# A change to a kernel

A Trainium2 kernel in raw Bass. Each change is traced through the code before it is run; then its result is given, and at the end why.

## The inputs

From the reference program:

~~~python
D_MODEL = 1024
BATCH = 1
SEQ = 512
DEPTH = 2
DEC_BATCH = 8
DEC_SEQ = 1
PAST_LEN = 4096
PAGE_SIZE = 128
D_MIX = 2 * D_MODEL
CONV_WIDTH = 4
CHUNK = 64
NORM_EPS = 1e-6
SSD_WIDTH = D_MIX // 2
SSD_HEAD_DIM = 64
SSD_HEADS = SSD_WIDTH // SSD_HEAD_DIM
SSD_GROUPS = 2
SSD_HPG = SSD_HEADS // SSD_GROUPS
SSD_STATE = 128
SSD_CONV_DIM = SSD_WIDTH + 2 * SSD_GROUPS * SSD_STATE
RET_WIDTH = D_MIX // 4
RET_HEADS = 4
RET_HEAD_DIM = RET_WIDTH // RET_HEADS
ROPE_BASE = 10000.0
LRU_WIDTH = D_MIX // 4
LRU_BLOCKS = 8
LRU_BLOCK_DIM = LRU_WIDTH // LRU_BLOCKS
LRU_C = 8.0
IN_WIDTH = SSD_WIDTH + SSD_CONV_DIM + SSD_HEADS + 4 * RET_WIDTH + 2 * LRU_WIDTH
PEER_KEYS = 128
PEER_EXPERTS = PEER_KEYS * PEER_KEYS
PEER_HEADS = 8
PEER_TOPK = 16
PEER_QUERY_DIM = 256
PEER_HALF = PEER_QUERY_DIM // 2
PEER_TOKEN_BLOCK = 256
kernel_name = 'hymba_ssd_retnet_rglru_peer_step'
~~~

The reference program's inputs, by name, type and shape:

~~~text
x_prompt: float32 [1, 512, 1024]
x_sample: float32 [8, 1, 1024]
state_ssd: float32 [2, 8, 16, 128, 64]
state_ssd_conv: float32 [2, 8, 3, 1536]
state_ret: float32 [2, 8, 4, 128, 128]
state_lru: float32 [2, 8, 512]
state_lru_conv: float32 [2, 8, 3, 512]
norm1_w: float32 [2, 1024]
w_in: float32 [2, 1024, 5648]
ssd_conv_w: float32 [2, 4, 1536]
ssd_conv_b: float32 [2, 1536]
ssd_dt_bias: float32 [2, 16]
ssd_a_log: float32 [2, 16]
ssd_d: float32 [2, 16]
ssd_norm_w: float32 [2, 1024]
lru_conv_w: float32 [2, 4, 512]
lru_conv_b: float32 [2, 512]
lru_wa: float32 [2, 8, 64, 64]
lru_ba: float32 [2, 512]
lru_wi: float32 [2, 8, 64, 64]
lru_bi: float32 [2, 512]
lru_lambda: float32 [2, 512]
w_out: float32 [2, 2048, 1024]
norm2_w: float32 [2, 1024]
peer_wq: float32 [2, 1024, 2048]
peer_keys: float32 [2, 8, 2, 128, 128]
peer_u: float32 [2, 16384, 1024]
peer_v: float32 [2, 16384, 1024]
final_norm_w: float32 [1024]
~~~

## The kernel

This version passes the check below. Parts that the changes do not touch are left out, as marked.

~~~python
from contextlib import ExitStack
import numpy as np
import concourse.bass as bass
from concourse import mybir
F32 = mybir.dt.float32
U32 = mybir.dt.uint32
ACT = mybir.ActivationFunctionType
ALU = mybir.AluOpType
AX = mybir.AxisListType
DEPTH, D, SEQ, NS = 2, 1024, 512, 8
T = SEQ + NS
HALF = T // 2
PAST = 4096
EPS = 1e-6
KT = D // 128
H_SSD, P_SSD, N_SSD = 16, 64, 128
H_RET, D_RET = 4, 128
KEYS, H_PEER, TOPK = 128, 8, 16
HC = 2 * H_PEER
SLOTS = H_PEER * TOPK
CH = 128
NCH = SEQ // CH
XBC, XR, KV, Q, Z, G, GATE = 0, 12, 16, 24, 28, 36, 40
NT = 44
Y_SSD, Y_RET, MIX = 16, 24, 28
UNITS = NT + 16 + 16
# ... lines 27 to 39 stand in the diff
CHEAD = 16
# ... lines 41 to 47 stand in the diff
            return ctx.enter_context(nc.sbuf_tensor(name, shape, F32))
        def sem(name):
            return ctx.enter_context(nc.semaphore(name))
        xT = sb("xT", [128, KT, T])
        hT = sb("hT", [128, KT, T])
        ring = sb("ring", [128, RING, 8, 128])
        C = sb("C", [128, NCST])
        mask = ctx.enter_context(nc.sbuf_tensor("mask", [128, 2, 128], mybir.dt.bfloat16))
# ... lines 56 to 67 left out
        PN = NT * T
        AN = PN + 11360
        AR = sb("AR", [128, AN])
        P = AR[:, 0:PN].rearrange("p (i t) -> p i t", t=T)
        top = [PN]
        def take(shape):
            n = int(np.prod(shape))
            ap = AR[:, top[0]:top[0] + n]
            top[0] += n
            assert top[0] <= AN, (top[0], AN)
            if len(shape) == 2:
                ap = ap.rearrange("p (a b) -> p a b", b=shape[1])
            if len(shape) == 3:
                ap = ap.rearrange("p (a b c) -> p a b c", b=shape[1], c=shape[2])
            return ap
# ... lines 83 to 95 left out
        S = take((H_SSD, P_SSD))
        Sr = take((H_RET, D_RET))
        top[0] = PN
# ... lines 99 to 103 left out
        top[0] = PN
# ... lines 105 to 112 left out
        R_CUM, R_NCUM, R_DT, R_TE = range(4)
        def row(i):
            return (rows_kept[0:H_SSD, i, :] if i < 4 else rows_tmp[0:H_SSD, i - 4, :])
# ... lines 116 to 128 stand in the diff
        i_f = take((HC, TOPK))
        c_top = take((H_PEER, TOPK))
        sel = take((H_PEER, TOPK)).bitcast(U32)
# ... lines 132 to 149 stand in the diff
        def halves(bank):
            return PS[:, bank:bank + 2, 0:HALF]
        def two(ap):
            return ap.rearrange("p (h t) -> p h t", h=2)
        def hs(i):
            return slice(i * HALF, (i + 1) * HALF)
        ld_x, ld_small, ld_keys = sem("ld_x"), sem("ld_small"), sem("ld_keys")
        ld_w = [sem(f"ld_w{i}") for i in range(RING)]
        w_free, pj, pj_free = sem("w_free"), sem("pj"), sem("pj_free")
# ... lines 159 to 161 left out
        conv, act_x, mixin = sem("conv"), sem("act_x"), sem("mixin")
        rot_p, rot_x = sem("rot_p"), sem("rot_x")
# ... lines 164 to 168 left out
        ck_seg, ck_exp, ck_m = sem("ck_seg"), sem("ck_exp"), sem("ck_m")
        ck_y, ck_yr, ck_ye = sem("ck_y"), sem("ck_yr"), sem("ck_ye")
        ck_st, ck_S, st_p = sem("ck_st"), sem("ck_S"), sem("st_p")
        s_t, s_tk = sem("s_t"), sem("s_tk")
        s_rm, s_bc, s_new = sem("s_rm"), sem("s_bc"), sem("s_new")
        s_y, s_ye = sem("s_y"), sem("s_ye")
        ld_s, st_s = ([sem(f"{n}_s{i}") for i in range(RING)] for n in ("ld", "st"))
        yn_y, yn_sq, yn_ss, yn_rt, yn_m = (sem(f"yn_{n}") for n in ("y", "sq", "ss", "rt", "m"))
        yn_g = sem("yn_g")
        lr_p, lr_a, lr_t = sem("lr_p"), sem("lr_a"), sem("lr_t")
# ... lines 179 to 193 stand in the diff
        def apart(eng):
            eng.sem_inc(passed, 1)
        class Order:
            def __init__(self, eng, s):
                self.eng, self.s, self.n, self.settled = eng, s, 0, 0
            def restart(self):
                assert self.settled == self.n
                apart(self.eng)
                self.eng.sem_clear(self.s)
                self.n = self.settled = 0
            def mark(self, ins):
                ins.then_inc(self.s, 1)
                self.n += 1
            def settle(self):
                self.eng.wait_ge(self.s, self.n)
                self.settled = self.n
# ... lines 210 to 231 stand in the diff
                        load_unit(g, s)
                for g in range(G_OUT + 1):
                    for s in range(RING):
                        if g == 0:
                            sp.wait_ge(w_free, freed + NT + s + 1)
                        elif g % 2:
                            sp.wait_ge(w_half, l * KT + (g // 2) * RING + s + 1)
                        else:
                            sp.wait_ge(pj, tiles + (g // 2 - 1) * RING + s + 1)
                        load_unit(G_IN + g, s)
                with sp.Fori(1, 4) as g:
# ... lines 243 to 292 stand in the diff
                pool.wait_ge(act_x, 16 * l + 16 + 1)
                pool.wait_ge(rot_x, 8 * l + 8 + 1)
                pool.wait_ge(dt_r, l + 1)
                apart(pool)
                with pool.Fori(0, NS // RING) as i:
                    for b in range(RING):
                        pool.wait_ge(st_s[b], 32 * (l * (NS // RING) + i) + 1)
# ... lines 300 to 322 left out
                pool.wait_ge(x_mid, KT * l + KT)
                apart(pool)
# ... lines 325 to 335 stand in the diff
        def _(pe):
            mm = pe.matmul
            def sums(src, bank, done, base):
                for k in range(KT):
                    pe.wait_ge(done, base + k + 1)
                    for h in range(2):
                        last = mm(PS[:, bank + h, 0:HALF], ones, src[:, k, hs(h)], start=(k == 0), stop=(k == KT - 1))
                return last
            def unit(l, g, s, b, k0, k1, src, first=True, final=True, normed=None):
                pe.wait_ge(ld_w[s], (l * (UNITS // RING) + g) * 16 + 16)
                for h in range(2):
                    for k in range(8):
                        if normed is not None and h == 0:
                            pe.wait_ge(n_h, normed + k + 1)
                        last = mm(PS[:, 2 * b + h, 0:HALF], ring[:, s, k, :], src[:, k0 + k, hs(h)],
# ... lines 351 to 357 stand in the diff
                pe.wait_ge(pj_free, tile0 + 1)
                for h in range(2):
                    for k in range(KT):
                        if h == 0:
                            pe.wait_ge(n_h, 2 * l * KT + k + 1)
                        last = mm(PS[0:H_SSD, 6 + h, 0:HALF], wd[:, k, :], hT[:, k, hs(h)], start=(k == 0), stop=(k == KT - 1))
# ... lines 364 to 506 left out
                with pe.Fori(0, 2) as g:
# ... lines 508 to 513 left out
                    for s in range(RING):
                        unit(l, NT // RING + 2 * g + 1, s, s, MIX + 8, None, P, first=False).then_inc(pj, 1)
                pe.wait_ge(pj_free, tile0 + NT + 1 + 5 + 2)
                sums(hT, 0, n_sq, (2 * l + 1) * KT).then_inc(n_ss, 1)
                with pe.Fori(0, 4) as g:
# ... lines 519 to 616 stand in the diff
                    act.wait_ge(pj, tile0 + g * RING + s + 2)
                    own.then(A(two(P[:, g * RING + s, :]), halves(2 * (s % 2)), func))
                    act.sem_inc(pj_free, 1)
                    act.sem_inc(w_free, 1)
                    act.sem_inc(done, 1)
# ... lines 622 to 705 left out
                A(two(rs), halves(4), ACT.Sqrt, bias=eps[:, 0:1], scale=1.0 / D).then_inc(yn_rt, 1)
                act.wait_ge(lr_a, 8 * l + 8)
                for i in range(4):
                    A(la[:, i, :], hT[:, i, :], ACT.Exp, scale=c8[:, 4, i:i + 1]).then_inc(lr_t, 1)
                    A(lt[:, i, :], hT[:, i, :], ACT.Tanh, scale=c8[:, 5, i:i + 1]).then_inc(lr_t, 1)
                act.wait_ge(lr_t, 9 * l + 8)
# ... lines 712 to 718 stand in the diff
                with act.Fori(0, 4) as g:
                    own.restart()
                    for s in range(RING):
                        act.wait_ge(pj, tile0 + NT + 9 + g * RING + s + 1)
                        own.then(A(two(qT[:, g * RING + s, :]), halves(2 * (s % 2)), ACT.Copy))
# ... lines 724 to 796 stand in the diff
        def _(dve):
            own = Order(dve, v_seq)
            ts, tt, stt = dve.tensor_scalar, dve.tensor_tensor, dve.scalar_tensor_tensor
            def norm(m, w_col):
                dve.wait_ge(n_rt, m + 1)
                own.then(dve.reciprocal(rs, rs))
                for k in range(KT):
                    stt(hT[:, k, :], xT[:, k, :], w_col[:, k:k + 1], rs, ALU.mult, ALU.mult).then_inc(n_h, 1)
            def log1p_of(e, s, w, acc):
# ... lines 806 to 812 left out
                own.then(stt(acc, acc, 1.0, s, ALU.add, ALU.mult))
            dve.memset(eps[:, :], EPS).then_inc(dt_q, 1)
# ... lines 815 to 821 stand in the diff
                norm(2 * l, col[:, C_N1:C_N1 + 8])
                dve.wait_ge(small_out, l + 1)
# ... lines 824 to 991 left out
                with dve.Fori(0, 2) as g:
                    own.restart()
                    for m in range(RING):
                        dve.wait_ge(pj, tile0 + NT + 1 + g * RING + m + 1)
                        X = two(xT[:, g * RING + m, :])
                        own.then(tt(X, X, halves(2 * m), ALU.add))
                        dve.sem_inc(x_mid, 1)
# ... lines 999 to 1092 stand in the diff
    import concourse.bacc as _bacc
    from concourse.bass_utils import run_bass_kernel_spmd as _run
    i = {k: np.ascontiguousarray(v) for k, v in inputs.items()}
# ... lines 1096 to 1098 left out
    ins = {"x": stream.reshape(T, KT, 128).transpose(2, 1, 0)}
# ... lines 1100 to 1104 left out
    units = lambda a: a.reshape(DEPTH, -1, 8, 128, a.shape[2] // 128, 128).transpose(0, 4, 1, 3, 2, 5).reshape(DEPTH, -1, 128, 8, 128)
    out_units = units(i["w_out"]).reshape(DEPTH, 2, 4, 2, 128, 8, 128).swapaxes(2, 3).reshape(DEPTH, 16, 128, 8, 128)
# ... lines 1107 to 1114 stand in the diff
        feat(i["norm1_w"]), feat(i["norm2_w"]),
        convw.reshape(DEPTH, 4, 16, 128).transpose(0, 3, 2, 1).reshape(DEPTH, 128, 64), feat(convb),
# ... lines 1117 to 1119 left out
    cbuf = np.concatenate([i["state_ssd_conv"], i["state_lru_conv"]], axis=3)
# ... lines 1121 to 1142 left out
    cst = np.concatenate([np.cos(ang), np.sin(ang), perm, np.eye(128), mask, dm, gam, te,
                          np.tile(np.arange(128.0)[None], (128, 1)), np.ones((128, 128))], axis=1).astype(np.float32)
    ins["cst"] = np.concatenate([cst, i["final_norm_w"].reshape(KT, 128).T], axis=1)
    outs = {"y": (128, KT, T), "o_ssd_p": (DEPTH, 128, 1024), "o_ret_p": (DEPTH, 128, 512), "o_tail": (DEPTH, 128, 16, 3),
            "o_cbuf": (DEPTH, 128, 16, 3, NS), "o_lru": (DEPTH, 128, 4, 1 + NS),
            "o_ssd_s": (DEPTH, NS, 128, 1024), "o_ret_s": (DEPTH, NS, 128, 512)}
# ... lines 1149 to 1156 stand in the diff
    y = r["y"].transpose(2, 1, 0).reshape(T, D)
    tail = r["o_tail"].transpose(0, 3, 2, 1).reshape(DEPTH, 1, 3, 2048)
# ... lines 1159 to 1167 left out
~~~

## The check

Each version is built for the chip and then run in the instruction-level simulator with its race detector on. The run must end, and the outputs must be finite and agree with the reference within bounds. A version can fail by a data race, a semaphore race, a deadlock, NaN or inf, wrong values, a read of memory that it has not written, or a refusal by the build. The simulator fills memory that was never written with NaN and refuses most reads of bytes that still belong to an earlier tile.

## Change 1, to the kernel above

~~~diff
--- before.py
+++ after.py
@@ -27,13 +27,14 @@
 RING = 4
 TILES_L = 1 + NT + 8 + 16
 TT = T // 5
-NB, BT = 13, T // 13
-QUADS = BT // 4
-GRP = 4
-NG = KEYS // GRP
-EARLY = NG // 2
-TILE_PAIR = 2 * (BT // 4)
-AB = BT
+NBLK = T // TT
+NBUF = 8
+GRP = 2
+NG = SLOTS // GRP
+EXPERTS = KEYS * KEYS
+ND = 4
+STEPS = 73
+EXP_AT = 90
 C_N1, C_N2, C_CW, C_CB, C_D, C_NW, C_BA, C_BI, C_LAM, NCOL = 0, 8, 16, 80, 96, 104, 112, 116, 120, 124
 K_COS, K_SIN, K_PERM, K_ID, K_MASK, K_DM, K_GAM, K_TE, K_IOTA, K_ONE, K_FW, NCST = np.cumsum(
     [0, T, T, 128, 128, 128, 4 * CH, 4 * CH, 4, 128, 128, 8]).tolist()
@@ -41,7 +42,7 @@
 GAMMA_CH = [float((1.0 - 2.0 ** (-5 - h)) ** CH) for h in range(H_RET)]
 GAMMA = [float(1.0 - 2.0 ** (-5 - h)) for h in range(H_RET)]
 SCALE = D_RET ** -0.5
-def decoder_step(nc, x, w, wdt, keys, u_tab, v_tab, cols, heads, cbuf, h0, wblk, s_ssd, s_ret, cst, gates, early,
+def decoder_step(nc, x, w, wdt, keys, uv_tab, cols, heads, cbuf, h0, wblk, s_ssd, s_ret, cst,
                  y, o_ssd_p, o_ret_p, o_tail, o_cbuf, o_lru, o_ssd_s, o_ret_s):
     with ExitStack() as ctx:
         def sb(name, shape):
@@ -116,13 +117,8 @@
         top[0] = PN + T
         rr, la, lt = (take((4, T)) for _ in range(3))
         top[0] = 0
-        U = [take((8, GRP * 128)) for _ in range(2)]
-        gh = take((2, T))
-        gijT = take((3, T))
-        PEER = top[0]
         qT = take((HC, T))
         kT = take((HC, KEYS))
-        qs = take((HC, TT))
         s_sb = take((HC, KEYS))
         s_top = take((HC, TOPK))
         i_u = take((HC, TOPK)).bitcast(U32)
@@ -132,18 +128,19 @@
         j_u = take((2, SLOTS)).bitcast(U32)
         j_f = take((2, SLOTS))
         gsum = take((2, H_PEER))
-        gij = take((3, SLOTS))
-        oh = take((SLOTS, TOPK))
+        pick = take((2, SLOTS))
+        gate = [take((SLOTS,)) for _ in range(2)]
+        idx = [take((SLOTS,)).bitcast(U32) for _ in range(2)]
         cand = take((H_PEER, TOPK * TOPK))
-        top[0] = PEER
-        stage = [take((KEYS, BT)) for _ in range(2)]
-        Ah = take((AB, 128))
-        Bh = take((AB, 128))
-        top[0] = PEER
-        V = [take((GRP, D)) for _ in range(2)]
-        gt = [take((NB, GRP * BT)) for _ in range(2)]
-        W = [take((GRP, T)) for _ in range(2)]
-        ga = [take((GRP, T)) for _ in range(2)]
+        oh = cand.rearrange("p h (k j) -> p (h k) j", j=TOPK)
+        hx = [take((D,)) for _ in range(2)]
+        y_tok = take((D,))
+        dg = [take((TT,)) for _ in range(ND)]
+        dots = take((SLOTS,))
+        act_d = take((SLOTS,))
+        cf = take((SLOTS,))
+        row_buf = [take((2, D)) for _ in range(NBUF - 2)]
+        row_buf += [ring[:, 2 * i:2 * i + 2, :, :].rearrange("p a b c -> p a (b c)") for i in range(2)]
         PS = ctx.enter_context(nc.psum_tensor("PS", [128, 8, 512], F32))
         ident, ones = C[:, K_ID:K_ID + 128], C[:, K_ONE:K_ONE + 128]
         iota = C[:, K_IOTA:K_IOTA + 128]
@@ -179,15 +176,12 @@
         lr_q, lr_r, lr_h = sem("lr_q"), sem("lr_r"), sem("lr_h")
         states_out, small_out = sem("states_out"), sem("small_out")
         x_mid, st_small = sem("x_mid"), sem("st_small")
-        q_in, q_cp, q_s, q_sc = sem("q_in"), sem("q_cp"), sem("q_s"), sem("q_sc")
-        q_sm, q_ex, q_g = sem("q_sm"), sem("q_ex"), sem("q_g")
-        q_tp, q_tr = sem("q_tp"), sem("q_tr")
-        q_free = sem("q_free")
-        g_ab, g_mm, g_cp = sem("g_ab"), sem("g_mm"), sem("g_cp")
-        g_out = [sem("g_out0"), sem("g_out1")]
-        ld_u, ld_v, ld_g = ([sem(f"ld_{n}{i}") for i in range(2)] for n in "uvg")
-        m_h, m_gelu, m_w, m_y, m_acc = (sem(f"m_{n}") for n in ("h", "gelu", "w", "y", "acc"))
-        a_out, ld_a = [sem("a_out0"), sem("a_out1")], [sem("ld_a0"), sem("ld_a1")]
+        q_in, q_s, q_sc = sem("q_in"), sem("q_s"), sem("q_sc")
+        q_sm, q_ex, q_idx = sem("q_sm"), sem("q_ex"), sem("q_idx")
+        x_tp, x_cp = sem("x_tp"), sem("x_cp")
+        ld_row = [sem(f"ld_row{i}") for i in range(NBUF)]
+        e_dot, e_act, e_cf, e_dg, e_mm = (sem(f"e_{n}") for n in ("dot", "act", "cf", "dg", "mm"))
+        y_cp, y_tp, m_acc = sem("y_cp"), sem("y_tp"), sem("m_acc")
         st_y = sem("st_y")
         passed = sem("passed")
         v_seq, a_seq = sem("v_seq"), sem("a_seq")
@@ -210,22 +204,21 @@
             def then(self, ins):
                 self.mark(ins)
                 self.settle()
-        H0, W0, Y0, GE0, ACC0, G0 = 2 * GRP, 2 * GRP, 2 * KT, 2, KT, AB // 4
         block = ctx.enter_context(nc.Block())
         @block.sync
         def _(sp):
             sp.dma_start(xT[:, :, :], x).then_inc(ld_x, 16)
             sp.dma_start(C[:, :], cst).then_inc(ld_x, 16)
-            for s, n in ((w_free, RING), (pj_free, 2), (m_h, H0), (m_w, W0), (m_y, Y0), (m_gelu, GE0), (m_acc, ACC0),
-                         (g_mm, G0), (g_cp, 2)):
+            for s, n in ((w_free, RING), (pj_free, 2)):
                 sp.sem_inc(s, n)
-            for s in (small_out, states_out, ck_seg, ck_S, ck_ye, ck_st, ck_m, s_new, s_ye, s_bc, act_x, rot_x, q_s, q_sc, q_g, q_tp, q_tr,
-                      *st_s, *g_out, *a_out):
+            for s in (small_out, states_out, ck_seg, ck_S, ck_ye, ck_st, ck_m, s_new, s_ye, s_bc, act_x, rot_x, *st_s):
                 sp.sem_inc(s, 1)
-            with sp.Fori(0, DEPTH) as l:
+            for l in range(DEPTH):
                 def load_unit(g, s):
                     sp.dma_start(ring[:, s, :, :], w[l, g * RING + s]).then_inc(ld_w[s], 16)
                 G_IN, G_OUT, freed, tiles = NT // RING, 4, (NT + 16) * l, l * TILES_L + NT + 1
+                if l > 0:
+                    sp.wait_ge(e_mm, l * NBLK * SLOTS)
                 with sp.Fori(0, G_IN) as g:
                     for s in range(RING):
                         sp.wait_ge(w_free, freed + g * RING + s + 1)
@@ -243,50 +236,15 @@
                     for s in range(RING):
                         sp.wait_ge(w_free, freed + NT + g * RING + s + 1)
                         load_unit(g + G_IN + G_OUT, s)
-                def load_u(j, n, b):
-                    sp.wait_ge(m_h, n * GRP + H0 - GRP)
-                    sp.dma_start(U[b], u_tab[l, j]).then_inc(ld_u[b], 16)
-                def load_gates_v(j, n, b):
-                    sp.wait_ge(m_w, n * GRP + W0 - GRP)
-                    sp.dma_start(gt[b], gates[:, :, bass.ds(j * GRP * BT, GRP * BT)].rearrange("n p c -> p n c")).then_inc(ld_g[b], 16)
-                    sp.wait_ge(m_y, n * KT + Y0 - KT)
-                    sp.dma_start(V[b], v_tab[l, j]).then_inc(ld_v[b], 16)
-                n0 = l * NG
-                load_u(0, n0, 0)
-                load_u(1, n0 + 1, 1)
-                with sp.Fori(0, EARLY // 2) as i:
-                    for b in range(2):
-                        for e in range(GRP):
-                            sp.wait_ge(m_gelu, (n0 + i * 2 + b) * GRP + e + 1 + GE0)
-                            sp.dma_start(early[i * 2 + b, :, e * T:(e + 1) * T], gh[:, e % 2, :]).then_inc(a_out[e % 2], 16)
-                        load_u(i * 2 + b + 2, n0 + i * 2 + b + 2, b)
-                sp.wait_ge(g_out[0], 16 * 7 * (l + 1) + 1)
-                apart(sp)
-                sp.wait_ge(g_out[1], 16 * 6 * (l + 1) + 1)
-                apart(sp)
-                with sp.Fori(0, (NG - EARLY) // 2 - 1) as i:
-                    for b in range(2):
-                        load_gates_v(i * 2 + b + EARLY, n0 + i * 2 + b, b)
-                        load_u(i * 2 + b + EARLY + 2, n0 + i * 2 + b + EARLY + 2, b)
-                for b in range(2):
-                    load_gates_v(NG - 2 + b, n0 + NG - EARLY - 2 + b, b)
-                for b in range(2):
-                    sp.wait_ge(a_out[b], 16 * 2 * EARLY * (l + 1) + 1)
-                    apart(sp)
-                with sp.Fori(0, EARLY // 2) as i:
-                    for b in range(2):
-                        n = n0 + NG - EARLY + i * 2 + b
-                        sp.wait_ge(m_w, n * GRP + W0 - GRP)
-                        sp.dma_start(ga[b].rearrange("p e t -> p (e t)"), early[i * 2 + b]).then_inc(ld_a[b], 16)
-                        load_gates_v(i * 2 + b, n, b)
             sp.wait_ge(n_h, KT * (2 * DEPTH + 1))
             sp.dma_start(y, hT[:, :, :]).then_inc(st_y, 16)
             sp.wait_ge(st_y, 16)
         @block.gpsimd
         def _(pool):
-            with pool.Fori(0, DEPTH) as l:
-                pool.wait_ge(m_acc, l * NG * KT + ACC0)
-                apart(pool)
+            for l in range(DEPTH):
+                if l > 0:
+                    pool.wait_ge(m_acc, 2 * NBLK * l)
+                    apart(pool)
                 for dst, src in ((col[:, :], cols[l]), (head[:, :], heads[l]), (cb[:, :, :, :], cbuf[l]),
                                  (lru0[:, :, :], h0[l]), (blk[:, :, :], wblk[l]), (wd[:, :, :], wdt[l])):
                     pool.dma_start(dst, src).then_inc(ld_small, 16)
@@ -325,11 +283,18 @@
                 pool.dma_start(kT, keys[l]).then_inc(ld_keys, 16)
                 pool.wait_ge(st_small, 48 * l + 48)
                 pool.sem_inc(small_out, 1)
-                pool.wait_ge(q_in, HC * l + HC)
-                apart(pool)
-                with pool.Fori(1, 5) as t:
-                    pool.wait_ge(q_s, l * 5 + t + 1)
-                    pool.tensor_copy(qs, qT.rearrange("p h (t c) -> p h t c", c=TT)[:, :, t, :]).then_inc(q_cp, 1)
+                for t in range(NBLK):
+                    n = l * NBLK + t
+                    pool.wait_ge(q_idx, n + 1)
+                    for s in range(SLOTS):
+                        b, g = s % NBUF, n * SLOTS + s
+                        if g >= NBUF:
+                            pool.wait_ge(e_mm, g - NBUF + 1)
+                        elif s < 2:
+                            pool.wait_ge(w_free, (l + 1) * (NT + 16) + RING)
+                        pool.indirect_dma_start(
+                            row_buf[b][0:TT].rearrange("p a d -> p (a d)"), None,
+                            uv_tab, bass.IndirectOffsetOnAxis(idx[t % 2][0:TT, s:s + 1], 0)).then_inc(ld_row[b], 16)
             pool.wait_ge(st_p, 32 * DEPTH)
             pool.wait_ge(st_small, 48 * DEPTH)
         @block.tensor
@@ -351,7 +316,7 @@
                                   start=(first and k == 0), stop=(final and k == 7), skip_group_check=True)
                 return last
             pe.wait_ge(ld_x, 32)
-            with pe.Fori(0, DEPTH) as l:
+            for l in range(DEPTH):
                 tile0 = l * TILES_L
                 sums(hT, 0, n_sq, 2 * l * KT).then_inc(n_ss, 1)
                 pe.wait_ge(ld_small, 96 * l + 96)
@@ -519,98 +484,66 @@
                     for s in range(RING):
                         pe.wait_ge(pj_free, tile0 + NT + 9 + g * RING + s + 1)
                         unit(l, NT // RING + 4 + g, s, s % 2, 0, 8, hT, normed=(2 * l + 1) * KT if s == 0 else None).then_inc(pj, 1)
-                def scores(n, transposed):
-                    pe.wait_ge(q_cp, n + 1)
-                    pe.wait_ge(q_sc, n + 1)
-                    pe.wait_ge(q_tr, transposed + 1)
+                def scores(t):
+                    n = l * NBLK + t
+                    pe.wait_ge(q_sc, n)
                     for j in range(HC):
-                        last = mm(PS[0:TT, 4 + j // 4, (j % 4) * KEYS:(j % 4 + 1) * KEYS], qs[:, j, :], kT[:, j, :], start=True, stop=True)
+                        last = mm(PS[0:TT, 4 + j // 4, (j % 4) * KEYS:(j % 4 + 1) * KEYS], qT[:, j, t * TT:(t + 1) * TT], kT[:, j, :],
+                                  start=True, stop=True)
                     last.then_inc(q_s, 1)
-                def product(n, b, e):
-                    pe.wait_ge(m_gelu, n * GRP + e + GE0 - 1)
-                    for h in range(2):
-                        for k in range(KT):
-                            last = mm(PS[:, 2 * (e % 2) + h, 0:HALF], U[b][:, k, e * 128:(e + 1) * 128],
-                                      hT[:, k, hs(h)], start=(k == 0), stop=(k == KT - 1))
-                    last.then_inc(m_h, 1)
-                def products(n, b, loads):
-                    pe.wait_ge(ld_u[b], 16 * loads)
-                    for e in range(GRP):
-                        product(n, b, e)
-                def choice(t, more):
-                    n = l * 5 + t
-                    products(l * NG + t * 2, 0, l * (NG // 2) + t + 1)
-                    if more:
-                        scores(n + 1, n)
-                    products(l * NG + t * 2 + 1, 1, l * (NG // 2) + t + 1)
-                    pe.wait_ge(q_g, n + 1 + 1)
-                    if more:
-                        pe.wait_ge(q_sc, n + 2 + 1)
-                    for j in range(3):
-                        last = pe.transpose(PS[:, 4, j * TT:(j + 1) * TT], gij[0:TT, j, :], C[0:TT, K_ID:K_ID + TT])
-                    last.then_inc(q_tp, 1)
+                def token_rows(t):
+                    n = l * NBLK + t
+                    if n > 0:
+                        pe.wait_ge(m_acc, 2 * max(n - 1, 0))
+                    for k in range(KT):
+                        last = pe.transpose(PS[0:TT, 2 + k // 4, (k % 4) * 128:(k % 4 + 1) * 128], hT[:, k, t * TT:(t + 1) * TT], ident)
+                    last.then_inc(x_tp, 1)
+                def feature_rows(t):
+                    n = l * NBLK + t
+                    pe.wait_ge(y_cp, n + 1)
+                    if t < NBLK - 1:
+                        pe.wait_ge(x_cp, n + 2)
+                    for k in range(KT):
+                        last = pe.transpose(PS[:, 2 + k // 4, (k % 4) * TT:(k % 4 + 1) * TT], y_tok[0:TT, k * 128:(k + 1) * 128], C[0:TT, K_ID:K_ID + TT])
+                    last.then_inc(y_tp, 1)
                 pe.wait_ge(ld_keys, 16 * l + 16)
+                pe.wait_ge(q_in, HC * l + HC)
                 pe.wait_ge(pj_free, tile0 + TILES_L + 2)
-                scores(l * 5, l * 5)
-                with pe.Fori(0, 4) as t:
-                    choice(t, True)
-                choice(4, False)
-                def gate_quad(n, q):
-                    pe.wait_ge(g_cp, n + q + 1)
-                    pe.wait_ge(g_ab, (n + q) * 8 + 8)
-                    for r in range(4):
-                        s = (4 * q + r) % AB
-                        last = mm(PS[:, 5 + q % 2, r * KEYS:(r + 1) * KEYS], Bh[:, s, :], Ah[:, s, :], start=True, stop=True)
-                    last.then_inc(g_mm, 1)
-                with pe.Fori(0, NB // 4) as i:
-                    for b in range(2):
-                        pe.wait_ge(ld_u[b], 16 * (l * (NG // 2) + i + 6))
-                        for e in range(GRP):
-                            product(l * NG + i * 2 + 10 + b, b, e)
-                            for q in range(e * TILE_PAIR // GRP, (e + 1) * TILE_PAIR // GRP):
-                                gate_quad(l * NB * QUADS + (i * 2 + b) * TILE_PAIR, q)
-                for q in range(QUADS):
-                    gate_quad(l * NB * QUADS + (NB - 1) * QUADS, q)
-                pe.wait_ge(g_cp, NB * QUADS * (l + 1) + 2)
-                def results(n, b, loads):
-                    pe.wait_ge(ld_v[b], 16 * loads)
-                    pe.wait_ge(m_w, n * GRP + GRP + W0)
-                    for d in range(KT):
-                        pe.wait_ge(m_acc, n * KT + d + ACC0 - 1)
+                scores(0)
+                token_rows(0)
+                for t in range(NBLK):
+                    if t < NBLK - 1:
+                        scores(t + 1)
+                    if t > 0:
+                        feature_rows(t - 1)
+                    if t < NBLK - 1:
+                        token_rows(t + 1)
+                    for s in range(SLOTS):
+                        g = (l * NBLK + t) * SLOTS + s
+                        pe.wait_ge(e_dg, g + 1)
                         for h in range(2):
-                            for e in range(GRP):
-                                last = mm(PS[:, 4 + 2 * (d % 2) + h, 0:HALF], V[b][:, e, d * 128:(d + 1) * 128],
-                                          W[b][:, e, hs(h)], start=(e == 0), stop=(e == GRP - 1))
-                        last.then_inc(m_y, 1)
-                u0, v0, ld0 = l * NG + EARLY, l * NG, l * (NG // 2)
-                LATE = NG - EARLY
-                products(u0, 0, ld0 + EARLY // 2 + 1)
-                with pe.Fori(0, LATE // 2 - 1) as i:
-                    products(u0 + i * 2 + 1, 1, ld0 + EARLY // 2 + i + 1)
-                    results(v0 + i * 2, 0, ld0 + i + 1)
-                    products(u0 + i * 2 + 2, 0, ld0 + EARLY // 2 + i + 2)
-                    results(v0 + i * 2 + 1, 1, ld0 + i + 1)
-                products(u0 + LATE - 1, 1, ld0 + NG // 2)
-                with pe.Fori(0, EARLY // 2 + 1) as i:
-                    for b in range(2):
-                        results(v0 + LATE - 2 + i * 2 + b, b, ld0 + LATE // 2 + i)
+                            last = mm(PS[0:TT, h, :], dg[s % ND][0:TT, :], row_buf[s % NBUF][0:TT, 1, h * 512:(h + 1) * 512],
+                                      start=(s == 0), stop=(s == SLOTS - 1))
+                        last.then_inc(e_mm, 1)
+                feature_rows(NBLK - 1)
             sums(hT, 0, n_sq, 2 * DEPTH * KT).then_inc(n_ss, 1)
         @block.scalar
         def _(act):
             A = act.activation
             own = Order(act, a_seq)
-            def norm(m, ready, base):
+            def norm(m, ready, base, step):
                 for k in range(KT):
-                    act.wait_ge(ready, base + k + 1)
+                    if base + k * step > 0:
+                        act.wait_ge(ready, base + k * step)
                     A(hT[:, k, :], xT[:, k, :], ACT.Square).then_inc(n_sq, 1)
                 act.wait_ge(n_ss, m + 1)
                 A(two(rs), halves(0), ACT.Sqrt, bias=eps[:, 0:1], scale=1.0 / D).then_inc(n_rt, 1)
             act.wait_ge(ld_x, 32)
             act.wait_ge(dt_q, 1)
-            with act.Fori(0, DEPTH) as l:
+            for l in range(DEPTH):
                 own.restart()
                 tile0 = l * TILES_L
-                norm(2 * l, m_acc, l * NG * KT + ACC0 - KT)
+                norm(2 * l, m_acc, 2 * NBLK * l, 0)
                 act.wait_ge(pj, tile0 + 1)
                 A(two(dtr[0:H_SSD, :]), PS[0:H_SSD, 6:8, 0:HALF], ACT.Copy).then_inc(dt_raw, 1)
                 def take_tile(g, s, func, done):
@@ -712,7 +645,7 @@
                 A(hT[:, 0:4, :], lt, ACT.Identity, bias=C[:, K_ONE:K_ONE + 1]).then_inc(lr_t, 1)
                 act.wait_ge(lr_q, l + 1)
                 A(lt, lt, ACT.Sqrt).then_inc(lr_r, 1)
-                norm(2 * l + 1, x_mid, KT * l)
+                norm(2 * l + 1, x_mid, KT * l + 1, 1)
                 for b in range(RING):
                     act.wait_ge(st_s[b], 32 * (NS // RING) * (l + 1) + 1)
                 apart(act)
@@ -724,73 +657,53 @@
                         act.sem_inc(pj_free, 1)
                         act.sem_inc(w_free, 1)
                         act.sem_inc(q_in, 1)
-                def early_gelu(j, e):
-                    n = l * NG + j
-                    act.wait_ge(m_h, n * GRP + e + 1 + H0)
-                    act.wait_ge(a_out[e % 2], 16 * (2 * (l * EARLY + j) + e // 2) + 1)
-                    A(two(gh[:, e % 2, :]), halves(2 * (e % 2)), ACT.Gelu).then_inc(m_gelu, 1)
-                def take_scores(n):
-                    act.wait_ge(q_s, n + 1 + 1)
+                def take_scores(t):
+                    n = l * NBLK + t
+                    act.wait_ge(q_s, n + 1)
                     A(s_sb[0:TT, :, :].rearrange("p a b -> p (a b)"), PS[0:TT, 4:8, :].rearrange("p a b -> p (a b)"), ACT.Copy).then_inc(q_sc, 1)
-                def choice(t, more):
-                    n = l * 5 + t
-                    for e in range(GRP):
-                        early_gelu(t * 2, e)
-                    if more:
-                        act.wait_ge(q_free, n + 1)
-                        take_scores(n + 1)
-                    for e in range(2):
-                        early_gelu(t * 2 + 1, e)
+                def take_tokens(t):
+                    n = l * NBLK + t
+                    act.wait_ge(x_tp, n + 1)
+                    A(hx[t % 2][0:TT, :], PS[0:TT, 2:4, :].rearrange("p a b -> p (a b)"), ACT.Copy).then_inc(x_cp, 1)
+                def take_results(t):
+                    n = l * NBLK + t
+                    act.wait_ge(e_mm, (n + 1) * SLOTS)
+                    A(y_tok[0:TT, :], PS[0:TT, 0:2, :].rearrange("p a b -> p (a b)"), ACT.Copy).then_inc(y_cp, 1)
+                def gate_exps(t):
+                    n = l * NBLK + t
                     act.wait_ge(q_sm, n + 1)
-                    A(gij[0:TT, 0, :], gij[0:TT, 0, :], ACT.Exp).then_inc(q_ex, 1)
-                    for e in range(2, GRP):
-                        early_gelu(t * 2 + 1, e)
-                    act.wait_ge(q_tp, n + 1 + 1)
-                    o = gijT[:, :, 4 * TT:T] if not more else gijT.rearrange("p a (t c) -> p a t c", c=TT)[:, :, t, :]
-                    A(o, PS[:, 4, 0:3 * TT].rearrange("p (a c) -> p a c", a=3), ACT.Copy).then_inc(q_tr, 1)
-                act.wait_ge(q_in, HC * (l + 1))
-                A(qs, qT[:, :, 0:TT], ACT.Copy).then_inc(q_cp, 1)
-                take_scores(l * 5)
-                with act.Fori(0, 4) as t:
-                    choice(t, True)
-                choice(4, False)
-                def gate_quad(n, q, b):
-                    act.wait_ge(g_mm, n + q + 1 + G0)
-                    o = 4 * (q % QUADS)
-                    A(stage[b][:, :, o:o + 4].rearrange("p k t -> p t k"),
-                      PS[:, 5 + q % 2, :].rearrange("p (t k) -> p t k", k=KEYS), ACT.Copy).then_inc(g_cp, 1)
-                def store_gates(n, blk_i, b):
-                    act.wait_ge(g_cp, n + 2)
-                    act.dma_start(gates[blk_i], stage[b].rearrange("p k t -> p (k t)")).then_inc(g_out[b], 16)
-                with act.Fori(0, NB // 4) as i:
-                    for b in range(2):
-                        n = l * NB * QUADS + (i * 2 + b) * TILE_PAIR
-                        for e in range(GRP):
-                            early_gelu(i * 2 + 10 + b, e)
-                            for q in range(e * TILE_PAIR // GRP, (e + 1) * TILE_PAIR // GRP):
-                                if q == 0:
-                                    act.wait_ge(g_out[0], 16 * (7 * l + i * 2 + b) + 1)
-                                if q == QUADS:
-                                    act.wait_ge(g_out[1], 16 * (6 * l + i * 2 + b) + 1)
-                                gate_quad(n, q, q // QUADS)
-                                if q % QUADS == QUADS - 1:
-                                    store_gates(n + q + 1, (i * 2 + b) * 2 + q // QUADS, q // QUADS)
-                n = l * NB * QUADS + (NB - 1) * QUADS
-                act.wait_ge(g_out[0], 16 * (7 * l + 6) + 1)
-                for q in range(QUADS):
-                    gate_quad(n, q, 0)
-                store_gates(n + QUADS, NB - 1, 0)
-                for b in range(2):
-                    act.wait_ge(g_out[b], 16 * (7, 6)[b] * (l + 1) + 1)
-                    apart(act)
-                    act.wait_ge(a_out[b], 16 * 2 * EARLY * (l + 1) + 1)
-                    apart(act)
-                with act.Fori(0, NG - EARLY) as i:
-                    for e in range(GRP):
-                        act.wait_ge(m_h, (l * NG + EARLY + i) * GRP + e + 1 + H0)
-                        act.wait_ge(m_w, (l * NG + i) * GRP + e + W0 - 1)
-                        A(two(gh[:, e % 2, :]), halves(2 * (e % 2)), ACT.Gelu).then_inc(m_gelu, 1)
-            norm(2 * DEPTH, m_acc, DEPTH * NG * KT + ACC0 - KT)
+                    A(gate[t % 2][0:TT, :], gate[t % 2][0:TT, :], ACT.Exp).then_inc(q_ex, 1)
+                def gelus(t, i):
+                    g = (l * NBLK + t) * NG + i
+                    act.wait_ge(e_dot, (g + 1) * GRP)
+                    A(act_d[0:TT, i * GRP:(i + 1) * GRP], dots[0:TT, i * GRP:(i + 1) * GRP], ACT.Gelu).then_inc(e_act, 1)
+                def diagonals(t, i):
+                    g = (l * NBLK + t) * NG + i
+                    act.wait_ge(e_cf, g + 1)
+                    for r in range(GRP):
+                        s = i * GRP + r
+                        if g * GRP + r >= ND:
+                            act.wait_ge(e_mm, g * GRP + r - ND + 1)
+                        A(dg[s % ND][0:TT, :], C[0:TT, K_ID:K_ID + TT], ACT.Copy, scale=cf[0:TT, s:s + 1]).then_inc(e_dg, 1)
+                take_scores(0)
+                take_tokens(0)
+                gate_exps(0)
+                for t in range(NBLK):
+                    if t < NBLK - 1:
+                        take_scores(t + 1)
+                    if t > 0:
+                        take_results(t - 1)
+                    if t < NBLK - 1:
+                        take_tokens(t + 1)
+                    gelus(t, 0)
+                    for i in range(1, NG):
+                        if i == EXP_AT // GRP and t < NBLK - 1:
+                            gate_exps(t + 1)
+                        gelus(t, i)
+                        diagonals(t, i - 1)
+                    diagonals(t, NG - 1)
+                take_results(NBLK - 1)
+            norm(2 * DEPTH, m_acc, 2 * NBLK * DEPTH, 0)
             for b in range(RING):
                 act.wait_ge(st_s[b], 32 * DEPTH * (NS // RING) + 1)
         @block.vector
@@ -815,7 +728,7 @@
             dve.wait_ge(ld_x, 32)
             dve.tensor_copy(mask[:, 0, :], ident)
             dve.tensor_copy(mask[:, 1, :], C[:, K_MASK:K_MASK + CH])
-            with dve.Fori(0, DEPTH) as l:
+            for l in range(DEPTH):
                 own.restart()
                 tile0 = l * TILES_L
                 dve.wait_ge(ld_small, 96 * l + 96)
@@ -999,94 +912,99 @@
                         dve.sem_inc(pj_free, 1)
                 own.restart()
                 norm(2 * l + 1, col[:, C_N2:C_N2 + 8])
-                with dve.Fori(0, 5) as t:
-                    own.restart()
-                    n = l * 5 + t
-                    R = slice(0, TT)
-                    def top16(vals, rows, out, idx):
-                        for half in range(2):
-                            o = slice(8 * half, 8 * half + 8)
-                            for i in range(rows):
-                                own.mark(dve.max(out[R, i, o], vals[R, i, :]))
-                            own.settle()
-                            for i in range(rows):
-                                own.mark(dve.max_index(idx[R, i, o], out[R, i, o], vals[R, i, :]))
-                            own.settle()
-                            if half == 0:
-                                for i in range(rows):
-                                    own.mark(dve.match_replace(vals[R, i, :], out[R, i, o], vals[R, i, :], -3.0e38))
-                                own.settle()
-                    dve.wait_ge(q_sc, n + 1 + 1)
-                    apart(dve)
-                    top16(s_sb, HC, s_top, i_u)
-                    dve.sem_inc(q_free, 1)
-                    own.mark(dve.tensor_copy(i_f[R], i_u[R]))
-                    pair = s_top[R].rearrange("p (h c) j -> p h c j", c=2)
-                    c4 = cand[R].rearrange("p h (a b) -> p h a b", b=TOPK)
-                    shape = [TT, H_PEER, TOPK, TOPK]
-                    own.then(tt(c4, pair[:, :, 0, :].unsqueeze(3).to_broadcast(shape), pair[:, :, 1, :].unsqueeze(2).to_broadcast(shape), ALU.add))
-                    top16(cand, H_PEER, c_top, sel)
-                    sel1 = sel[R].rearrange("p h k -> p (h k)")
-                    own.mark(ts(j_u[R, 0, :], sel1, 4, None, ALU.logical_shift_right))
-                    own.mark(ts(j_u[R, 1, :], sel1, 15, None, ALU.bitwise_and))
-                    dve.wait_ge(q_tp, n + 1)
-                    own.then(tt(gij[R, 0, :].rearrange("p (h k) -> p h k", k=TOPK), c_top[R],
-                                c_top[R, :, 0:1].to_broadcast([TT, H_PEER, TOPK]), ALU.subtract))
-                    dve.sem_inc(q_sm, 1)
-                    own.then(dve.tensor_copy(j_f[R], j_u[R]))
-                    for side in range(2):
-                        own.then(tt(oh[R], C[R, K_IOTA:K_IOTA + TOPK].unsqueeze(1).to_broadcast([TT, SLOTS, TOPK]),
-                                    j_f[R, side, :].unsqueeze(2).to_broadcast([TT, SLOTS, TOPK]), ALU.is_equal))
+                own.restart()
+                R = slice(0, TT)
+                grid = [TT, H_PEER, TOPK, TOPK]
+                pair = s_top[R].rearrange("p (h c) j -> p h c j", c=2)
+                def top_part(vals, rows, out, ids, part):
+                    half, what = (0, 0, 0, 1, 1)[part], ("max", "find", "drop", "max", "find")[part]
+                    o = slice(8 * half, 8 * half + 8)
+                    for i in rows:
+                        if what == "max":
+                            own.mark(dve.max(out[R, i, o], vals[R, i, :]))
+                        elif what == "find":
+                            own.mark(dve.max_index(ids[R, i, o], out[R, i, o], vals[R, i, :]))
+                        else:
+                            own.mark(dve.match_replace(vals[R, i, :], out[R, i, o], vals[R, i, :], -3.0e38))
+                def select(side):
+                    return i_f[R].rearrange("p (h c) j -> p h c j", c=2)[:, :, side, :].unsqueeze(2).to_broadcast(grid)
+                def choose(t, step):
+                    n = l * NBLK + t
+                    own.settle()
+                    if step == 0:
+                        dve.wait_ge(q_sc, n + 1)
+                    if step < 40:
+                        top_part(s_sb, range(2 * (step % 8), 2 * (step % 8) + 2), s_top, i_u, step // 8)
+                    elif step == 40:
+                        own.mark(dve.tensor_copy(i_f[R], i_u[R]))
+                        own.mark(tt(cand[R].rearrange("p h (a b) -> p h a b", b=TOPK), pair[:, :, 0, :].unsqueeze(3).to_broadcast(grid),
+                                    pair[:, :, 1, :].unsqueeze(2).to_broadcast(grid), ALU.add))
+                    elif step < 61:
+                        i = (step - 41) % 4
+                        top_part(cand, range(2 * i, 2 * i + 2), c_top, sel, (step - 41) // 4)
+                    elif step == 61:
+                        sel1 = sel[R].rearrange("p h k -> p (h k)")
+                        own.mark(ts(j_u[R, 0, :], sel1, 4, None, ALU.logical_shift_right))
+                        own.mark(ts(j_u[R, 1, :], sel1, 15, None, ALU.bitwise_and))
+                        tt(gate[t % 2][R].rearrange("p (h k) -> p h k", k=TOPK), c_top[R],
+                           c_top[R, :, 0:1].to_broadcast([TT, H_PEER, TOPK]), ALU.subtract).then_inc(q_sm, 1)
+                    elif step == 62:
+                        own.mark(dve.tensor_copy(j_f[R], j_u[R]))
+                    elif step < 69:
+                        side, what = (step - 63) // 3, (step - 63) % 3
                         oh4 = oh[R].rearrange("p (h k) j -> p h k j", k=TOPK)
-                        own.then(tt(oh4, oh4, i_f[R].rearrange("p (h c) j -> p h c j", c=2)[:, :, side, :].unsqueeze(2).to_broadcast(shape), ALU.mult))
-                        own.then(dve.tensor_reduce(gij[R, 1 + side, :].unsqueeze(2), oh[R], AX.X, ALU.add))
-                    dve.wait_ge(q_ex, n + 1)
-                    g3 = gij[R, 0, :].rearrange("p (h k) -> p h k", k=TOPK)
-                    own.then(dve.tensor_reduce(gsum[R, 0, :].unsqueeze(2), g3, AX.X, ALU.add))
-                    own.then(dve.reciprocal(gsum[R, 1, :], gsum[R, 0, :]))
-                    tt(g3, g3, gsum[R, 1, :].unsqueeze(2).to_broadcast([TT, H_PEER, TOPK]), ALU.mult).then_inc(q_g, 1)
-                dve.wait_ge(q_tr, 5 * l + 5 + 1)
-                own.restart()
-                with dve.Fori(0, T // AB) as i:
-                    for s in range(AB):
-                        if s % 4 == 0:
-                            dve.wait_ge(g_mm, (l * (T // AB) + i) * (AB // 4) + s // 4 + 1)
-                        t = bass.ds(i * AB + s, 1)
-                        ts(Ah[:, s, :], iota, gijT[:, 1, t], gijT[:, 0, t], ALU.is_equal, ALU.mult).then_inc(g_ab, 1)
-                        ts(Bh[:, s, :], iota, gijT[:, 2, t], None, ALU.is_equal).then_inc(g_ab, 1)
-                def gating(n, b, loads, early_loads=None):
-                    dve.wait_ge(ld_g[b], 16 * loads)
-                    if early_loads is not None:
-                        dve.wait_ge(ld_a[b], 16 * early_loads)
-                    dve.wait_ge(m_y, n * KT + Y0 - KT)
-                    for e in range(GRP):
-                        if early_loads is None:
-                            dve.wait_ge(m_gelu, (n + EARLY) * GRP + e + 1 + GE0)
-                        g = gh[:, e % 2, :] if early_loads is None else ga[b][:, e, :]
-                        tt(W[b][:, e, :].rearrange("p (n c) -> p n c", c=BT), g.rearrange("p (n c) -> p n c", c=BT),
-                           gt[b][:, :, e * BT:(e + 1) * BT], ALU.mult).then_inc(m_w, 1)
-                def adding(n):
-                    for d in range(KT):
-                        dve.wait_ge(m_y, n * KT + d + 1 + Y0)
-                        X = two(xT[:, d, :])
-                        tt(X, X, halves(4 + 2 * (d % 2)), ALU.add).then_inc(m_acc, 1)
-                n0, ld0 = l * NG, l * (NG // 2)
-                LATE = NG - EARLY
-                gating(n0, 0, ld0 + 1)
-                with dve.Fori(0, LATE // 2 - 1) as i:
-                    gating(n0 + i * 2 + 1, 1, ld0 + i + 1)
-                    adding(n0 + i * 2)
-                    gating(n0 + i * 2 + 2, 0, ld0 + i + 2)
-                    adding(n0 + i * 2 + 1)
-                gating(n0 + LATE - 1, 1, ld0 + LATE // 2)
-                adding(n0 + LATE - 2)
-                with dve.Fori(0, EARLY // 2) as i:
-                    for b in range(2):
-                        n = n0 + LATE + i * 2 + b
-                        gating(n, b, ld0 + LATE // 2 + i + 1, l * (EARLY // 2) + i + 1)
-                        adding(n - 1)
-                adding(n0 + NG - 1)
-                dve.wait_ge(m_acc, KT * NG * (l + 1) + ACC0)
+                        if what == 0:
+                            own.mark(tt(oh[R], C[R, K_IOTA:K_IOTA + TOPK].unsqueeze(1).to_broadcast([TT, SLOTS, TOPK]),
+                                        j_f[R, side, :].unsqueeze(2).to_broadcast([TT, SLOTS, TOPK]), ALU.is_equal))
+                        elif what == 1:
+                            own.mark(tt(oh4, oh4, select(side), ALU.mult))
+                        else:
+                            own.mark(dve.tensor_reduce(pick[R, side, :].unsqueeze(2), oh[R], AX.X, ALU.add))
+                    elif step == 69:
+                        own.mark(ts(pick[R, 0, :], pick[R, 0, :], float(KEYS), float(l * EXPERTS), ALU.mult, ALU.add))
+                    elif step == 70:
+                        tt(idx[t % 2][R, :], pick[R, 0, :], pick[R, 1, :], ALU.add).then_inc(q_idx, 1)
+                        dve.wait_ge(q_ex, n + 1)
+                        own.mark(dve.tensor_reduce(gsum[R, 0, :].unsqueeze(2), gate[t % 2][R].rearrange("p (h k) -> p h k", k=TOPK), AX.X, ALU.add))
+                    elif step == 71:
+                        own.mark(dve.reciprocal(gsum[R, 1, :], gsum[R, 0, :]))
+                    elif step == 72:
+                        g3 = gate[t % 2][R].rearrange("p (h k) -> p h k", k=TOPK)
+                        own.mark(tt(g3, g3, gsum[R, 1, :].unsqueeze(2).to_broadcast([TT, H_PEER, TOPK]), ALU.mult))
+                def dot(t, s):
+                    g = (l * NBLK + t) * SLOTS + s
+                    dve.wait_ge(ld_row[s % NBUF], 16 * (g // NBUF + 1))
+                    u = row_buf[s % NBUF][R, 0, :]
+                    dve.tensor_tensor_reduce(u, u, hx[t % 2][R, :], 1.0, 0.0, ALU.mult, ALU.add, dots[R, s:s + 1]).then_inc(e_dot, 1)
+                def coefficients(t, i):
+                    g = (l * NBLK + t) * NG + i
+                    dve.wait_ge(e_act, g + 1)
+                    o = slice(i * GRP, (i + 1) * GRP)
+                    tt(cf[R, o], act_d[R, o], gate[t % 2][R, o], ALU.mult).then_inc(e_cf, 1)
+                def add_results(t):
+                    n = l * NBLK + t
+                    dve.wait_ge(y_tp, n + 1)
+                    for i in range(2):
+                        X = xT[:, 4 * i:4 * i + 4, t * TT:(t + 1) * TT]
+                        tt(X, X, PS[:, 2 + i, 0:4 * TT].rearrange("p (k c) -> p k c", c=TT), ALU.add).then_inc(m_acc, 1)
+                for step in range(STEPS):
+                    choose(0, step)
+                for t in range(NBLK):
+                    own.settle()
+                    dve.wait_ge(x_cp, l * NBLK + t + 1)
+                    for i in range(NG):
+                        for r in range(GRP):
+                            dot(t, i * GRP + r)
+                        if i > 0:
+                            coefficients(t, i - 1)
+                        if i == 4 and t > 0:
+                            add_results(t - 1)
+                        for step in range(max(i - 6, 0) * GRP, max(i - 5, 0) * GRP):
+                            if t < NBLK - 1 and step < STEPS:
+                                choose(t + 1, step)
+                    coefficients(t, NG - 1)
+                add_results(NBLK - 1)
+                dve.wait_ge(m_acc, 2 * NBLK * (l + 1))
             own.restart()
             norm(2 * DEPTH, C[:, K_FW:K_FW + 8])
 def kernel(**inputs):
@@ -1107,8 +1025,7 @@
     ins["w"] = np.concatenate([units(w_main), out_units, units(i["peer_wq"])], axis=1)
     ins["wdt"] = cut(2560, 2576).reshape(DEPTH, 8, 128, 16).transpose(0, 2, 1, 3)
     ins["keys"] = i["peer_keys"].reshape(DEPTH, HC, KEYS, 128).transpose(0, 3, 1, 2)
-    ins["u_tab"] = i["peer_u"].reshape(DEPTH, NG, GRP * 128, 8, 128).transpose(0, 1, 4, 3, 2)
-    ins["v_tab"] = i["peer_v"].reshape(DEPTH, NG, GRP, 128, D).transpose(0, 1, 3, 2, 4)
+    ins["uv_tab"] = np.concatenate([i["peer_u"], i["peer_v"]], axis=2).reshape(DEPTH * EXPERTS, 2 * D)
     convw = np.concatenate([i["ssd_conv_w"], i["lru_conv_w"]], axis=2)
     convb = np.concatenate([i["ssd_conv_b"], i["lru_conv_b"]], axis=1)
     ins["cols"] = np.concatenate([
@@ -1149,8 +1066,6 @@
     nc = _bacc.Bacc("TRN2", target_bir_lowering=False, num_devices=1)
     ins = {n: np.ascontiguousarray(a, dtype=np.float32) for n, a in ins.items()}
     args = {n: nc.dram_tensor(n, a.shape, F32, kind="ExternalInput").ap() for n, a in ins.items()}
-    args["gates"] = nc.dram_tensor("gates", (NB, 128, KEYS * BT), F32, kind="Internal").ap()
-    args["early"] = nc.dram_tensor("early", (EARLY, 128, GRP * T), F32, kind="Internal").ap()
     args |= {n: nc.dram_tensor(n, s, F32, kind="ExternalOutput").ap() for n, s in outs.items()}
     decoder_step(nc, **args)
     r = _run(nc, [ins], core_ids=[0]).results[0]
~~~

### Trace

1. Hunks in order.
- Constants: NBLK=5, TT=104, NBUF=8, GRP=2, NG=64, ND=4, STEPS=73, EXP_AT=90; the gate-table sizes go.
- Signature: `uv_tab` replaces `u_tab`, `v_tab`, `gates`, `early`.
- Arena: qT, kT, selection buffers, two `gate`, two `idx`, `oh` over `cand`, two `hx`, `y_tok`, four `dg`, six `row_buf` in AR and two in `ring`.
- Semaphores: x_tp, x_cp, ld_row, e_*, y_cp, y_tp are new; m_acc loses its initial count.
- SP: unrolled layers, one e_mm wait, expert loads removed.
- Pool: 128 indirect gathers per block.
- PE: scores (banks 4-7), token_rows and feature_rows (banks 2-3), slot matmuls (banks 0-1).
- ACT: score, token and result copies, Exp, Gelu, diagonals.
- DVE: `choose` in 73 steps, `dot`, `coefficients`, `add_results`.
- Host: builds `uv_tab`, drops two DRAM tensors.

2. Space. qT 8320, kT to 10368, s_sb to 12416, the small selection tiles to 13968, pick to 14224, gate to 14480, idx to 14736, cand to 16784, hx to 18832, y_tok to 19856, dg to 20272, dots, act_d and cf to 20656, six row buffers to 32944. AN is 22880 + 11360 = 34240. It fits, with 1296 floats (5184 bytes) left. `cand` viewed as (128,16) holds the same 2048 floats as (8,256).

3. Is s_sb overwritten while DVE still selects from it, now that q_free is gone? ACT runs `take_scores(1)` only after `gate_exps(0)`, whose `act.wait_ge(q_sm, n + 1)` needs step 61; each `choose` opens with `own.settle()`, so steps 0 to 39 have completed. For later blocks `gate_exps(t + 1)` at i=45 comes before the `take_scores(t + 2)` of the next trip. Closed.

4. Is `idx` rewritten under a gather? Step 70 for t+1 runs at i=41 of block t. By then DVE has passed the ld_row waits of every slot of block t-1, the last user of that half. Those gathers have landed. Closed by `dve.wait_ge(ld_row[s % NBUF], ...)`.

5. Can a gather land in the ring buffers (s=6,7) while weights are in use? In layer 0 the `elif s < 2` wait for w_free 64 precedes s=6 on the same queue. In layer 1, g=646 waits for e_mm 639, which is stale, but q_idx 6 depends on q_sc, then q_s, and scores follow `pe.wait_ge(q_in, HC * l + HC)`; ACT copied each query tile after its matmul. That closes through q_idx.
The reload by SP waits for e_mm 640, and e_mm follows dg, cf, gelu and dot.

6. PSUM banks 2-3 are shared by token_rows and feature_rows. `token_rows(n)` waits for m_acc 2(n-1), so add_results(n-2) has read the banks; feature_rows(t-1) waits for x_cp t+1, so ACT has copied the tokens. As protection both counts are right. The question left is whether each wait can be met where it stands.

7. Block 0 of layer 0, by hand. PE: scores(0), token_rows(0) with n=0 and no wait. ACT copies both; DVE chooses block 0 and passes q_ex. Loop t=0 on PE: scores(1) waits for q_sc 1, met. token_rows(1): n=1, m_acc ≥ 2*max(0,0) = 0, passes. But should it not wait for x_cp before overwriting banks 2-3, which ACT copies for block 0? scores(1) waits only for q_sc 1, and take_tokens(0) follows take_scores(0) on ACT, so q_sc 1 does not cover the copy. Between scores(1) and token_rows(1) there is no other wait on PE at t=0, since `if t > 0` skips feature_rows.

8. So token_rows(1) writes banks 2-3 while `take_tokens(0)` may still read them. x_cp 1 is waited on by DVE, and by PE only in feature_rows as x_cp 2. Does PE pass through another wait that follows ACT's copy? e_dg waits come after token_rows(1). Nothing orders the pair: token_rows(1) needs only q_sc 1, and 16 score matmuls stand between. This is an unordered PE write against an ACT read of the same bytes. Whether it overlaps in time depends on the schedule: token_rows(0) finishes before or during the ACT score copy of 2048 columns, about 1.9 µs by the Trainium skill's ScalarE page, and the token copy of 1024 columns then takes about 1 µs. After q_sc 1, PE runs scores(1), 16 matmuls of 128 columns, fp32 cost not stated, and then the transposes.

9. Block 1. PE at t=1: scores(2); feature_rows(0) needs y_cp 1 and x_cp 2; then `token_rows(2)`: n=2, `pe.wait_ge(m_acc, 2 * max(n - 1, 0))` is m_acc ≥ 2. m_acc starts at 0, as its initial increment was removed. The first two increments come from add_results(0).

10. Where is add_results(0)? On DVE in block t=1, `if i == 4 and t > 0`. Before it DVE executes i=1: dots 2 and 3, then `coefficients(1, 0)`, with g=64, so `dve.wait_ge(e_act, 65)`. Block 0 gave exactly 64 e_act increments. The 65th is gelus(1,0) on ACT.

11. ACT at t=1: take_scores(2), take_results(0), then `take_tokens(2)`, which waits for x_tp 3, and only after that gelus(1,0). x_tp 3 comes from token_rows(2) on PE.

12. The ring closes: PE token_rows(2) waits for m_acc 2; DVE reaches add_results(0) only past e_act 65; ACT reaches that gelu only past x_tp 3; x_tp 3 is PE's token_rows(2). No other instruction increments m_acc, e_act or x_tp.
A second cycle has the same root: dot(1,8) needs gather g=136, for which pool waits for e_mm 129, the first matmul of block 1, also behind token_rows(2).

13. Is the t=0 pass able to reach this point? gelus, diagonals and matmuls of block 0: dg reuse waits for e_mm g-3, gathers for e_mm g-7. DVE's coefficients lag its dots by one group of two, ACT's diagonals lag gelus by one, so about four slots are in flight, under eight. Choose(1) steps run at i=6 to 42, and q_sm at i=36 precedes gate_exps(1) at i=45; step 70 at i=41 waits for q_ex 2. ACT gives this at its i=45, after gelus(0,44), which needs e_dot 90; DVE at the end of i=41 has issued only 84 dots.

14. That is a still earlier knot: EXP_AT // GRP is 45. ACT before `gate_exps(1)` runs gelus(0,44), needing e_dot (44+1)*2 = 90, slots 88 and 89. Step 70 falls in range((i-6)*2,(i-5)*2): i=41 gives 70 and 71. DVE waits there for q_ex 2 with 84 dots done. ACT stops at gelus(0,42), which needs e_dot 86. So block 0 already locks DVE and ACT, on every schedule.

15. Weighing. The hang of step 14 is certain in the first expert block of layer 0; steps 9 to 12 give another in block 1. The unordered pair on banks 2-3 from steps 7 and 8 is met earlier in program order, and the detector could name it first, though ACT's copy may simply finish before the transposes. New operands look legal. The forecast is a hang, with a data race as the main alternative.

Verdict before the run: it deadlocks (chance of passing: 3 in 100).

### Result

The version failed with a data race.

~~~text
PsumBankConflict: PSUM bank conflict (core 0): PE WRITE(PS) and the earlier Activation READ(PS) both use PSUM bank 2, partitions 0-31, and nothing orders them: the earlier instruction is Activation instruction #264 and engine PE is only synchronized with Activation instructions through #263.
Prior Instruction I-13127 : ACT Activation wait:S[x_tp]>=1 out=[dt.float32@AR_set+16784:[[34240, 104], [1, 1024]]] in=[dt.float32@PS_set+1024:[[4096, 104], [1, 1024]], 0, 1, 0] func=ActivationFunctionType.Copy  update:S[x_cp]++1
Current Instruction I-6994 :  PE Matmult wait:S[m_acc]>=0 out=[dt.float32@PS_set+1024:[[4096, 104], [1, 128]]] in=[dt.float32@C_set+1168:[[2716, 128], [1, 128]], dt.float32@hT_set+104:[[4160, 128], [1, 104]]] start_tensor_calc=True stop_tensor_calc=True is_transpose=True tile_size=(128, 128) tile_position=(0, 0) 
~~~

## Trying a fix

Steps 7 and 8 found it: PE I-6994 is the first transpose of token_rows(1), waiting only for m_acc 0, while Activation #264, take_tokens(0), reads bank 2 unordered. token_rows needs x_cp n. The patch also opens the cycles of steps 12 and 14.

~~~diff
--- before.py
+++ after.py
@@ -35,5 +35,5 @@
 ND = 4
 STEPS = 73
-EXP_AT = 90
+EXP_AT = 80
 C_N1, C_N2, C_CW, C_CB, C_D, C_NW, C_BA, C_BI, C_LAM, NCOL = 0, 8, 16, 80, 96, 104, 112, 116, 120, 124
 K_COS, K_SIN, K_PERM, K_ID, K_MASK, K_DM, K_GAM, K_TE, K_IOTA, K_ONE, K_FW, NCST = np.cumsum(
@@ -495,4 +495,5 @@
                     n = l * NBLK + t
                     if n > 0:
+                        pe.wait_ge(x_cp, n)
                         pe.wait_ge(m_acc, 2 * max(n - 1, 0))
                     for k in range(KT):
@@ -998,5 +999,5 @@
                         if i > 0:
                             coefficients(t, i - 1)
-                        if i == 4 and t > 0:
+                        if i == 0 and t > 0:
                             add_results(t - 1)
                         for step in range(max(i - 6, 0) * GRP, max(i - 5, 0) * GRP):
~~~

x_cp n puts every earlier token copy before token_rows(n). add_results(t-1) at i=0 needs only feature_rows(t-1), so m_acc 2t arrives before ACT must take tokens t+1. Exp at i=40 needs dots through group 39 and q_sm from i=36, ahead of the q_ex wait at i=41. No tile or semaphore is added. The main risk is a hidden fault in the gathers, the index arithmetic or code left out, which this first failure stopped short of. Chance of passing: 79 in 100.

The patched version passed the check.

The run confirms that the patched version has neither the race nor a deadlock, in the simulator and not on a chip. It cures the fault by real order. No run tested a hunk alone, so the two hunks against the cycles are not proven singly. The try says that add_results(t-1) at i=0 "needs only feature_rows(t-1)". DVE also runs the first two dots of block t ahead of it. Their gathers wait only for q_idx and for matmuls of block t-1, so they close no cycle. By the code, `gate_exps` would fit anywhere from i=36 to i=42.

## Why change 1 failed

The message and the Trainium skill's PSUM page give the rule: two engines on one bank and quadrant must be kept apart. That page makes an overlap on a chip a PSUM_COLLISION with wrong data. No run here shows whether this pair would overlap in time on a chip.

Before the change, `scores` in the kernel above waited for `pe.wait_ge(q_tr, transposed + 1)`, so ACT's copy out of bank 4 was complete before PE wrote it again.

The trace in hindsight. Steps 7 and 8 found the pair. The error is in step 15, which ranked by certainty: the hang is "certain" while the copy "may simply finish before the transposes". That treats an overlap in time as what counts, although step 8 had written that nothing orders the pair. `token_rows(1)` waits for no dot, while the gather of slot 8 waits for e_mm 1, a matmul that PE issues after `token_rows(1)`. Both hangs lie beyond that gather, so the pair is met first.

Step 6 is false in "As protection both counts are right": at n=1 the m_acc count is 0, as step 7 showed without naming the correction. The same gap recurs at t=0 of layer 1, where `m_acc` 10 does not cover x_cp 6. No step noted it, and the general `pe.wait_ge(x_cp, n)` closes it too.

The two hangs hold by the code, though the failing run stopped before either. EXP_AT 90 needs 90 dots against 84, and `take_tokens(2)` precedes `gelus(1,0)`. In the patched version EXP_AT 80 needs 80 dots, and `add_results` runs at i=0, ahead of the first `coefficients` of its block, so it no longer waits for that gelu.

To carry over. When two engines hand a PSUM bank back and forth, check the first trips for a reuse wait that evaluates to 0 or is skipped, and rank an unordered pair that the program issues early above a later hang, because the message names missing order rather than measured overlap.
